# A change to a kernel

A Trainium2 kernel in Tile. Each change is traced through the code before it is run; then its result is given, and at the end why.

## The inputs

From the reference program:

~~~python
D_MODEL = 1024
BATCH = 1
SEQ = 512
DEPTH = 1
D_RNN = 1280
RNN_BLOCKS = 10
RNN_BW = D_RNN // RNN_BLOCKS
CONV_W = 4
LRU_C = 8.0
N_HEADS = 8
HEAD_DIM = 128
D_ATT = N_HEADS * HEAD_DIM
KV_RANK = 256
IDX_HEADS = 8
IDX_DIM = 64
TOPK_MAX = 256
Q_BLOCK = 128
IDX_SCALE = IDX_DIM ** -0.5 * IDX_HEADS ** -0.5
ATT_SCALE = HEAD_DIM ** -0.5
N_GROUPS = 4
EXP_PER_GROUP = 8
N_EXPERTS = N_GROUPS * EXP_PER_GROUP
TOP_K_INNER = 2
D_EXPERT = 512
MOE_BLOCK = 128
N_BRANCH = 2
EPS = 1e-6
SPLITS = (D_RNN, D_RNN, D_ATT, KV_RANK, IDX_HEADS * IDX_DIM, IDX_DIM, IDX_HEADS, N_BRANCH * D_MODEL)
D_IN = sum(SPLITS)
DEPTH_2 = 2
GRID_W = 64
NA_HEADS = 8
NA_HEAD_DIM = 64
NA_WIDTH = NA_HEADS * NA_HEAD_DIM
NA_WIN_ROWS = 8
NA_WIN_COLS = 16
NA_COL_BLOCK = NA_WIN_COLS
NA_KEY_COL_BLOCK = 2 * NA_WIN_COLS
DIFF_HEADS = 4
DIFF_HEAD_DIM = 64
DIFF_QK_WIDTH = DIFF_HEADS * 2 * DIFF_HEAD_DIM
DIFF_V_WIDTH = DIFF_HEADS * 2 * DIFF_HEAD_DIM
MLA_HEADS = 8
MLA_NOPE_DIM = 64
MLA_V_DIM = 64
def setup_inputs(seed=0):
    out = dict(first_inputs(seed))
    for name, value in second_inputs(seed + 1).items():
        if name != "x":
            out[name + "_2"] = value
    return out
def setup_inputs(seed=0):
    import zlib
    import numpy as np
    out = dict(_drawn_inputs(seed))
    spreads = {}
    factors = {'b_mod': 3.206,
     'norm1_g': 5.235,
     'conv_b': 6.79,
     'b_rg_a': 8.0,
     'b_rg_x': 8.0,
     'kv_norm_g': 8.0,
     'norm2_g': 7.306,
     'b_group': 7.373,
     'b_expert': 8.0,
     'final_g': 5.48,
     'b_gate_2': 8.0,
     'na_rpb_2': 8.0,
     'diff_lambda_2': 6.224,
     'diff_subln_g_2': 8.0,
     'mla_q_norm_g_2': 8.0,
     'mla_kv_norm_g_2': 8.0,
     'w_mla_qb_2': 5.013,
     'w_mla_kvb_2': 2.988}
    for name, (base, spread) in spreads.items():
        noise = np.random.default_rng([zlib.crc32(name.encode()), seed]).standard_normal(out[name].shape)
        drawn = base * np.exp(spread * noise) if base else spread * noise
        out[name] = __import__('jax').numpy.asarray(drawn.astype(out[name].dtype))
    for name, factor in factors.items():
        out[name] = (out[name] * factor).astype(out[name].dtype)
    return out
~~~

## The kernel

This version passes the check below. Parts that the changes do not touch are left out, as marked.

~~~python
import math
from contextlib import ExitStack
import numpy as np
import concourse.bass as bass
import concourse.tile as tile
from concourse import mybir
from concourse.bass import ds
F32 = mybir.dt.float32
F32R = mybir.dt.float32r
BF16 = mybir.dt.bfloat16
I32 = mybir.dt.int32
AF = mybir.ActivationFunctionType
OP = mybir.AluOpType
AX = mybir.AxisListType.X
PSUM = bass.MemoryType.PSUM
DRAM = bass.MemoryType.DRAM
T = 512
D = 1024
NEG = -1e30
ALPHA = 4.0 ** 0.25
D_FF = 2816
SHIFT = 20.0
# ... lines 23 to 53 left out
def build(ctx, tc, I, out, dbg=None):
    nc = tc.nc
    V, S, G, PE = nc.vector, nc.scalar, nc.gpsimd, nc.tensor
    cp = ctx.enter_context(tc.tile_pool(name="cp", bufs=1))
    sb = ctx.enter_context(tc.tile_pool(name="sb", bufs=1))
    pp = ctx.enter_context(tc.tile_pool(name="pp", bufs=1, space=PSUM))
    dr = ctx.enter_context(tc.tile_pool(name="dr", bufs=1, space=DRAM))
    load = nc.sync.dma_start
    NB = dict(PG=24, PT=6, SG=5, SA=7, LO=4, RAW=3, WH=3, WL=3, SM=24)
    uid = [0]
    def t_(shape, dt, tag, name):
        uid[0] += 1
        return sb.tile(shape, dt, tag=tag, bufs=NB[tag], name=f"{name}_{uid[0]}")
    def pg(name, dt=F32R, shape=(128, 2, 512)):
        return t_(list(shape), dt, "PG", name)
    def pt_(name, dt=F32R, shape=(128, 2, 512)):
        return t_(list(shape), dt, "PT", name)
    def weave(*streams):
        live = [[g, n, 0] for g, n in streams]
        while live:
            s = min(live, key=lambda e: e[2] / e[1])
            s[2] += 1
            try:
                next(s[0])
            except StopIteration:
                live.remove(s)
# ... lines 80 to 94 left out
    def sg(name, w=512, dt=F32):
        return t_([128, w], dt, "SG", name)
    def sa(name, w=512, dt=F32):
        return t_([128, w], dt, "SA", name)
    def sm(name, w, dt=F32):
        return t_([128, w], dt, "SM", name)
    def mmp(name, tag="mm"):
        uid[0] += 1
        return pp.tile([128, 512], F32, tag=tag, bufs=dict(mm=4, tr=3, po=1)[tag], name=f"{name}_{uid[0]}")
    def trp(name):
        return mmp(name, "tr")
    def const(name, shape, dt=F32):
        return cp.tile(list(shape), dt, name=name)
    def f(ap):
        return ap.bitcast(F32)
    def split(hi, lo, src, eng=None):
        S.copy(hi, src)
        (eng or V).tensor_tensor(lo, src, f(hi), OP.subtract)
    def split_sb(hi, lo, src):
        V.tensor_copy(hi, src)
        V.tensor_tensor(lo, src, f(hi), OP.subtract)
# ... lines 116 to 147 left out
    def rsqrt(v, n):
        y = sm("rsy", n)
        S.activation(y, v, AF.Abs_reciprocal_sqrt)
        t = sm("rst", n)
        V.tensor_tensor(t, y, y, OP.mult)
        V.scalar_tensor_tensor(t, t, -0.5, v, OP.mult, OP.mult)
        V.scalar_tensor_tensor(t, t, 1.5, y, OP.add, OP.mult)
        return t
# ... lines 156 to 170 left out
    def bn_part(src, st=None, j=0, k=1):
        if st is None:
            st = sm("bst", 6 * k)
        V.bn_stats(st[:, 6 * j:6 * j + 6], src)
        return st
    def bn_done(st):
        mv = sm("bmv", 2)
        V.bn_aggr(mv, st.rearrange("p (a b) -> p a b", b=6))
        return mv
    def bn(src, n):
        k = -(-n // 512)
        st = None
        for j in range(k):
            st = bn_part(src[:, j * 512:min(n, j * 512 + 512)], st, j, k)
        return bn_done(st)
    def rms_stat(src, n, eps):
        return rms_of(bn(src, n), eps)
    def rms_of(mv, eps):
        v = sm("msq", 1)
        V.scalar_tensor_tensor(v, mv[:, 0:1], mv[:, 0:1], mv[:, 1:2], OP.mult, OP.add)
        V.tensor_scalar(v, v, eps, None, OP.add)
        return rsqrt(v, 1)
    def ln_stat(mv, v):
        r = rsqrt(v, 1)
        nm = sm("bnm", 1)
        V.scalar_tensor_tensor(nm, mv[:, 0:1], -1.0, r, OP.mult, OP.mult)
        return r, nm
    def transposed(tiles, name, evac):
        w = tiles[0].shape[1]
        for k in range(w // 128):
            b = trp(f"{name}{k}")
            for i in range(4):
                PE.transpose(b[:, i * 128:(i + 1) * 128], tiles[i][:, k * 128:(k + 1) * 128], ident)
            evac(k, b)
    def affine_pages(tiles, gcol, bcol, name):
        pages = []
        def ev(k, b):
            s = sg("aff")
            if bcol is None:
                S.activation(s, b, AF.Copy, scale=gcol[:, k:k + 1])
            else:
                S.activation(s, b, AF.Identity, bias=bcol[:, k:k + 1], scale=gcol[:, k:k + 1])
            p = pg(name)
            split_sb(p[:, 0], p[:, 1], s)
            pages.append(p)
        transposed(tiles, name, ev)
        return pages
    def groups(kt, g):
        n = -(-kt // g)
        base, r = divmod(kt, n)
        o, k = [], 0
        for i in range(n):
            w = base + (1 if i < r else 0)
            o.append((k, w))
            k += w
        return o
    def mm3(ps, l, r, start, stop):
        mmk(ps, [(l, r)], start, stop)
    def mmk(ps, pairs, start, stop):
        for n, (l, r) in enumerate(pairs):
            PE.matmul(ps, l[0], r[1], start=start and n == 0, stop=False)
            PE.matmul(ps, l[1], r[0], start=False, stop=False)
        for n, (l, r) in enumerate(pairs):
            PE.matmul(ps, l[0], r[0], start=False, stop=stop and n == len(pairs) - 1)
    def stacked_k(src, name, view=lambda t: t):
        p = pg(name)
        for m in range(2):
            own, other = slice(64 * m, 64 * m + 64), slice(64 - 64 * m, 128 - 64 * m)
            S.copy(view(p[own, m]), src[own])
            V.tensor_tensor(view(p[other, m]), src[own], f(view(p[own, m])), OP.subtract)
        return p
    def stacked_q(src, name):
        p = pg(name)
        lo = t_([128, 2, 512], F32R, "LO", name)
        for m in range(2):
            own, other = slice(64 * m, 64 * m + 64), slice(64 - 64 * m, 128 - 64 * m)
            S.copy(p[own, m], src[own])
            V.tensor_tensor(lo[own, m], src[own], f(p[own, m]), OP.subtract)
            G.tensor_copy(lo[other, m], f(lo[own, m]))
            G.tensor_copy(p[other, m], f(p[own, m]))
        return p, lo
    def mm_stacked(ps, q, k, m, cols):
        PE.matmul(ps, q[1][:, m, cols], k, start=True, stop=False)
        PE.matmul(ps, q[0][:, m, cols], k, start=False, stop=True)
    class FM:
        def __init__(self, W, xs, base, end, eng=None):
            self.eng = eng
            self.W, self.xs, self.base, self.end = W, xs, base, end
            self.kgs = groups(len(xs), 8)
            self.cur = -1
        def fetch(self, c0):
            gi = (c0 - self.base) // 256
            if gi != self.cur:
# ... lines 264 to 268 left out
                for k0, g in self.kgs:
                    r = t_([128, g, gw], F32, "RAW", "raw")
                    load(r, self.W[k0 * 128:(k0 + g) * 128, g0:g0 + gw].rearrange("(k p) n -> p k n", p=128))
                    self.raws.append(r)
            return c0 - self.g0
        def early(self, cols, name="fm"):
            o = []
            for fm, c0 in cols:
                o0 = fm.fetch(c0)
                hi = t_([128, 8, 128], F32R, "WH", "wh")
                lo = t_([128, 8, 128], F32R, "WL", "wl")
                split(hi, lo, fm.raws[0][:, :, o0:o0 + 128], fm.eng)
                o.append((mmp(name), hi, lo))
            for tk in (slice(0, 256), slice(256, 512)):
                for ps, hi, lo in o:
                    mmk(ps[:, tk], [((hi[:, k], lo[:, k]), (x[:, 0, tk], x[:, 1, tk])) for k, x in enumerate(self.xs)], True, True)
            return [ps for ps, _, _ in o]
        def tile(self, c0, w=128, name="fm"):
            o = self.fetch(c0)
            ps = mmp(name)
            kt = len(self.xs)
            for (k0, g), raw in zip(self.kgs, self.raws):
                hi = t_([128, g, w], F32R, "WH", "wh")
                lo = t_([128, g, w], F32R, "WL", "wl")
                split(hi, lo, raw[:, :, o:o + w], self.eng)
                xs = self.xs[k0:k0 + g]
                mmk(ps[0:w, :], [((hi[:, k], lo[:, k]), (x[:, 0], x[:, 1])) for k, x in enumerate(xs)],
                    k0 == 0, k0 + g == kt)
            return ps
    class TM:
        def __init__(self, kt, W, c0, n, name="tm", lead=0, tail=0):
            self.kt, self.W, self.c0, self.n, self.name, self.lead, self.tail = kt, W, c0, n, name, lead, tail
            gr = 2048 // n
            raws = [(k, min(gr, kt - k)) for k in range(0, kt, gr)] if n == 512 else groups(kt, gr)
            self.pieces = [(k0, k1, g1) for k0, g in raws for k1, g1 in groups(g, 1024 // n)]
            self.size = dict(raws)
            self.raw = {}
            for p in self.pieces[:lead]:
                self.fetch(p[0])
            self.first = None
        def fetch(self, k0):
            n, g = self.n, self.size[k0]
            if k0 not in self.raw:
                self.raw[k0] = t_([128, g, n], F32, "RAW", "raw")
                load(self.raw[k0], self.W[k0 * 128:(k0 + g) * 128, self.c0:self.c0 + n].rearrange("(k p) n -> p k n", p=128))
            return self.raw[k0]
        def piece(self, p, page=None):
            k0, k1, g1 = p
            raw = self.fetch(k0)
            if page is not None:
                hi, lo = page("wh"), page("wl")
            else:
                hi = t_([128, g1, self.n], F32R, "WH", "wh")
                lo = t_([128, g1, self.n], F32R, "WL", "wl")
            split(hi, lo, raw[:, k1:k1 + g1, :])
            return k0 + k1, g1, hi, lo
        def prepare(self):
            if self.first is None:
                self.first = [self.piece(p) for p in self.pieces[:self.lead]]
            return self
        def run(self, xs, evac, nxt=None):
            n, kt = self.n, self.kt
            pss = [None] * 4
            def products(i, k, g, hi, lo):
                if pss[i] is None:
                    pss[i] = mmp(f"{self.name}{i}")
                tk = slice(i * 128, (i + 1) * 128)
                mmk(pss[i][:, 0:n], [((xs[k + m][:, 0, tk], xs[k + m][:, 1, tk]), (hi[:, m], lo[:, m])) for m in range(g)],
                    k == 0, k + g == kt)
            end = len(self.pieces) - self.tail
            self.prepare()
            if self.lead:
                for i in range(4):
# ... lines 342 to 357 left out
    def dense_tm_g(xs, W, c0, n, evac, name="tm", **k):
        yield from TM(len(xs), W, c0, n, name, **k).run(xs, evac)
    def lagging(gen, later, lag=1):
        for _ in gen:
            while len(later) > lag:
                later.pop(0)()
        while later:
            later.pop(0)()
    def dense_tm(*a, **k):
        for _ in dense_tm_g(*a, **k):
            pass
# ... lines 369 to 391 left out
    PLAN = [(1, 1, 1, 1), (0, 0, 0, 0), (1, 1, 0, 0), (1, 1, 1, 1)]
    def mod_weights(j):
        raws = []
        k0 = 0
        while k0 < 8:
            big = PLAN[j][k0 // 2]
            g = 4 if big else 2
            raw = t_([128, g, 2, 256], F32, "RAW" if big else "PT", "raw")
            for t in range(2):
                load(raw[:, :, t], w_mod[k0 * 128:(k0 + g) * 128, t * 1024 + j * 256:t * 1024 + (j + 1) * 256]
# ... lines 402 to 405 left out
    def index_weights(j):
        raw = pg("qiw", F32)
        load(raw, w_in[j * 256:(j + 1) * 256, 3840:4352].rearrange("(k p) n -> p k n", p=128))
        return raw
    def modulation(j, raws):
        acc = sa("macc")
        a2 = acc.rearrange("p (t n) -> p t n", t=2)
        for k in range(8):
            src = raws[k]
            if k == 0:
                V.tensor_scalar(a2, src, csil[:, 0:1], None, OP.mult)
            else:
                V.scalar_tensor_tensor(a2, src, csil[:, k:k + 1], a2, OP.mult, OP.add)
        return acc
    def modulated_input(j, acc):
        ps = trp("modc")
        for m in range(4):
            PE.matmul(ps[:, m:m + 1], acc[:, m * 128:(m + 1) * 128], ones[:, 0:1], start=True, stop=True)
        c2 = slice(2 * j, 2 * j + 2)
        V.tensor_tensor(modc[:, c2], ps[:, 0:2], col["b_mod"][:, c2], OP.add)
# ... lines 426 to 437 left out
    def index_queries(j, raw):
        hi = t_([128, 2, 512], F32R, "WH", "wh")
        lo = t_([128, 2, 512], F32R, "WL", "wl")
        split(hi, lo, raw, G)
        for m in range(4):
            cs = slice(m * 128, m * 128 + 128)
            mmk(qps[m], [((hi[:, t, cs], lo[:, t, cs]), (uT[2 * j + t][:, 0], uT[2 * j + t][:, 1])) for t in range(2)],
                j == 0, j == 3)
# ... lines 446 to 461 left out
    def ev_ckv(i, ps):
        r = rms_stat(ps, 256, 1e-6)
        c = sg("chat", 256)
        S.activation(c, ps, AF.Copy, scale=r)
        chat.append(c)
# ... lines 467 to 469 left out
    ps = fm.tile(4352, 72)
# ... lines 471 to 504 left out
    def top_k(r0, r1):
        for r in range(r0, r1):
            for i in range(1, 4):
                m8 = sm("m8", 8)
                V.max(m8, sel[i])
                V.match_replace(sel[i], m8, sel[i], -3e38)
                yield
        if r1 == 16:
            for i in range(1, 4):
                V.tensor_scalar(sel[i], sel[i], -1e38, NEG, OP.is_gt, OP.mult)
# ... lines 515 to 541 left out
    gate_d = dr.tile([16, 128, 512], F32, name="gate_d")
    gT = []
    def gate(d):
        pga = fma.tile(4424 + 128 * d)
        th = sg("ga")
        S.activation(th, pga, AF.Sigmoid)
        load(gate_d[d], th)
    def rg_first(b, keep):
# ... lines 550 to 555 left out
        ps = fmx.tile(128 * b)
# ... lines 557 to 564 left out
    def rg_gates(b, w2, xc, y, keep):
        wh, wl = w2[:, 0], w2[:, 1]
        pr = trp("rga")
        mm3(pr, (wh[:, 0], wl[:, 0]), (xc[:, 0], xc[:, 1]), True, True)
        pi = trp("rgx")
        mm3(pi, (wh[:, 1], wl[:, 1]), (xc[:, 0], xc[:, 1]), True, True)
        tx = pt_("tx", F32)
        t, gx = tx[:, 0], tx[:, 1]
        S.activation(t, pr, AF.Sigmoid, bias=col["b_rg_a"][:, b:b + 1])
        S.activation(gx, pi, AF.Sigmoid, bias=col["b_rg_x"][:, b:b + 1])
        G.tensor_tensor(gx, gx, y, OP.mult)
        keep.append((b, t, gx))
# ... lines 577 to 595 left out
    def rg_last(b, a, u, gx, y):
# ... lines 597 to 602 left out
        ps = fmg.tile(1280 + 128 * b)
# ... lines 604 to 612 left out
    def rg_lru():
        prev = []
        for g in range(6):
            keep = []
            for n in range(2):
                if g < 5:
# ... lines 619 to 621 left out
                    yield
                if prev:
                    rg_last(*prev[n])
                    yield
                if g < 5:
                    gates()
            if g < 5:
                prev = rg_decay(keep)
                yield
    def chain(*gs):
        for g in gs:
            yield from g
    weave((rg_lru(), 36), (chain(index_scores(), top_k(0, 8)), 50))
    A_d = dr.tile([8, 128, 512], F32, name="A_d")
    fmy = FM(I["w_rnn_out"][0], gT, 0, 1024)
    def branch_a():
        for d in range(8):
            th = sg("ga")
            load(th, gate_d[d])
            pya = fmy.tile(128 * d)
            V.tensor_tensor(th, th, pya, OP.mult)
            load(A_d[d], th)
            yield
    mod_d = dr.tile([4, 1024], F32, name="mod_d")
    def mod_rows(m0, m1):
        for m in range(m0, m1):
# ... lines 648 to 658 left out
            for hf in range(2):
# ... lines 660 to 662 left out
                ps = trp("mrow")
                PE.matmul(ps[0:1, :], ones[:, 0:1], a[:, cs], start=True, stop=True)
                V.tensor_tensor(br[0:1, :], br[0:1, :], ps[0:1, :], OP.add)
                if m == 2:
# ... lines 667 to 679 left out
    P_d = dr.tile([16 * 960], F32, name="P_d")
# ... lines 681 to 685 left out
    E_d = dr.tile([8, 16 * 512 + 64], F32, name="E_d")
# ... lines 687 to 692 left out
    Bd = dr.tile([16, 128, 512], F32, name="Bd")
# ... lines 694 to 698 left out
    for l in range(2):
        lv = sg("lv", 256)
        load(lv, I["diff_lambda_2"][l].rearrange("a b -> (a b)").partition_broadcast(128))
        lp = sg("lp", 128)
        lv4 = lv.rearrange("p (a t b) -> p a t b", a=2, t=2)
# ... lines 704 to 716 left out
    def queries(h):
        ps = fmq.tile(2560 + 128 * h)
        p = pg("qT")
        split(p[:, 0], p[:, 1], ps)
        qT[h] = p
    def gate_b():
        for d in range(10, 16):
            gate(d)
            yield
    att = []
    kv = {}
    def latent_kv(g):
        raw = t_([128, 2, 2, 256], F32, "RAW", "raw")
        for n, nm in enumerate(("w_uk", "w_uv")):
            load(raw[:, n], I[nm][0].rearrange("(k p) h d -> p k (h d)", p=128)[:, :, g * 256:g * 256 + 256])
# ... lines 732 to 735 left out
        for hh in range(2):
            ps = mmp("ak")
            ks = slice(hh * 128, (hh + 1) * 128)
            mmk(ps, [((hi[:, 0, k, ks], lo[:, 0, k, ks]), (cT[k][:, 0], cT[k][:, 1])) for k in range(2)], True, True)
            p = pg("kP")
            split(p[:, 0], p[:, 1], ps)
            kps.append(p)
        for u in range(2):
            ps = mmp("av")
            for m in range(2):
                tk = slice((2 * u + m) * 128, (2 * u + m + 1) * 128)
                mmk(ps[:, m * 256:(m + 1) * 256], [((cT[k][:, 0, tk], cT[k][:, 1, tk]), (hi[:, 1, k], lo[:, 1, k]))
                                                   for k in range(2)], True, True)
            p = pg("vP")
            split(p[:, 0], p[:, 1], ps)
# ... lines 751 to 753 left out
    def att_score(h, i):
# ... lines 755 to 763 left out
        ps = trp("as")
        tk = slice(i * 128, (i + 1) * 128)
        mm3(ps[:, 0:n], (q[:, 0, tk], q[:, 1, tk]), (kP[:, 0, 0:n], kP[:, 1, 0:n]), True, True)
        if i % 2 == 0:
            Pr["bm"] = t_([128, 2, 512], F32, "LO", "bm")
# ... lines 769 to 779 left out
    def att_out(h, j):
        n = 512 - 128 * j
        b = trp("apt")
        for i in range(j, 4):
            PE.transpose(b[:, (i - j) * 128:(i - j + 1) * 128], Pr[h, i][:, j * 128:(j + 1) * 128], ident)
        pt = pt_("pt")
        split(pt[:, 0, 0:n], pt[:, 1, 0:n], b[:, 0:n])
        return lambda: att_products(h, j, pt)
    def att_products(h, j, pt):
        if j == 0:
            Pr["po"] = mmp("ao", "po")
        po, vP = Pr["po"], kv[h // 2][1]
        n = 512 - 128 * j
        hd = slice((h % 2) * 128, (h % 2) * 128 + 128)
        mm3(po[:, j * 128:512], (vP[j][:, 0, hd], vP[j][:, 1, hd]), (pt[:, 0, 0:n], pt[:, 1, 0:n]), j == 0, j == 3)
        if j == 3:
            p = pg("att")
            split(p[:, 0], p[:, 1], po)
            att.append(p)
    weave((pipelined(8, att_score, att_out), 36), (gate_b(), 6), (mod_rows(1, 4), 13))
    fmb = FM(I["w_att_out"][0], att, 0, 1024)
    mT = []
    for d in range(8):
        ps = fmb.tile(128 * d)
        a = sg("A")
        load(a, A_d[d])
        v = sg("mv")
        load(v, gate_d[8 + d])
        V.tensor_tensor(v, v, ps, OP.mult)
        G.tensor_tensor(v, v, a, OP.add)
        p = pg("mT")
        hi, lo = (p[:, n].rearrange("p (c r) -> p r c", r=8) for n in range(2))
        split(hi, lo, v.rearrange("p (r c) -> p r c", r=8))
        mT.append(p)
    def row(name, src):
        t = pg(name, F32, (128, 1024))
        load(t, src.partition_broadcast(128))
        return t
    g1R = row("g1R", mod_d[0])
    carved = [None, 1024]
    def carve(name, shape, dt=F32):
        n = int(np.prod(shape[1:]))
        if carved[1] + n > 1024:
            carved[0], carved[1] = carve_pages.pop(0), 0
        a = carved[0][:, carved[1]:carved[1] + n]
        carved[1] += n
        if len(shape) == 3:
            a = a.rearrange("p (a b) -> p a b", b=shape[2])
        elif len(shape) == 4:
            a = a.rearrange("p (a b c) -> p a b c", b=shape[2], c=shape[3])
        return a if dt == F32 else a.bitcast(dt)
    carve_pages = [pg("carve", F32, (128, 1024))]
    for p in carve_pages:
        G.memset(p[:, 0:1], 0.0)
    h1, h1t = [], []
    xv = I["x"][0].rearrange("(r c) d -> c r d", r=8)
    for i in range(4):
        x = t_([128, 2, 512], F32, "LO", "h1")
        h1t.append(x.rearrange("p t n -> p (t n)"))
        x = [x[:, hf] for hf in range(2)]
        for hf in range(2):
# ... lines 841 to 851 left out
    V.memset(oneb, 1.0)
    sh2R = row("sh2R", mod_d[1])
    sc2R = row("sc2R", mod_d[2])
    u2_d = dr.tile([512, 1024], F32, name="u2_d")
    wge = t_([128, 8, 36], F32, "SG", "wge")
# ... lines 857 to 869 left out
        def ev(i, ps):
            t = sg("mixt")
            V.tensor_tensor(t, ps, g1R[:, cs], OP.mult)
            V.tensor_tensor(h1[i][hf], h1[i][hf], t, OP.add)
            sts[i] = bn_part(h1[i][hf], sts.get(i), hf, 2)
            if hf == 0:
                hss[i] = pt_("u2", F32, (128, 1024))
            G.tensor_tensor(hss[i][:, cs], h1[i][hf], sc2R[:, cs], OP.mult)
            if hf:
                modulated(i)
        return ev
    def modulated(i):
        r = rms_of(bn_done(sts[i]), 1e-6)
        u = hss[i]
        for hf in range(2):
            cs = slice(hf * 512, hf * 512 + 512)
            V.scalar_tensor_tensor(u[:, cs], u[:, cs], r, sh2R[:, cs], OP.mult, OP.add)
        later.append(lambda: logits(i, u))
    def logits(i, u):
# ... lines 889 to 891 left out
        for q in range(2):
# ... lines 893 to 897 left out
            for k in range(4):
                cs = slice(k * 128, k * 128 + 128)
                ks.append(((wgh[:, 4 * q + k], wgl[:, 4 * q + k]), (p[:, 0, cs], p[:, 1, cs])))
        mmk(lg[0:36, i * 128:(i + 1) * 128], ks, True, True)
    for hf in range(2):
        lagging(dense_tm_g(mT, I["w_out"][0], hf * 512, 512, ev_mix(hf), "mix", tail=3 * hf), later, 2)
# ... lines 904 to 912 left out
    def bc(ap, n):
        return ap.unsqueeze(2).to_broadcast([128, 4, n])
    def br(ap, n):
        return ap.unsqueeze(1).to_broadcast([128, 4, n])
    def first_max(vals, n, name, oh):
        mx = carve(name + "m", [128, 4])
        V.tensor_reduce(mx, vals, AX, OP.max)
        V.tensor_tensor(oh, vals, bc(mx, n), OP.is_equal)
        V.tensor_tensor(oh, oh, br(rio[:, 0:n], n), OP.mult)
        ix = carve(name + "i", [128, 4])
        V.tensor_reduce(ix, oh, AX, OP.max)
        V.tensor_tensor(oh, oh, bc(ix, n), OP.is_equal)
        return mx
# ... lines 926 to 957 left out
    CAP = 64
    slot_tiles = [(const(f"tok{n}", [128, w], I32), const(f"ids{n}", [128, w], I32), const(f"gts{n}", [128, w]))
                  for n, w in enumerate((16, 32))]
    def halves(dst, src, paired):
        if not paired:
            return [(dst, src)]
        s2 = src.rearrange("p (j t) -> p t j", t=2)
        return [(dst[0:CAP], s2[0:CAP, 0]), (dst[CAP:128], s2[CAP:128, 1])]
    def slots(tiles, base, paired):
        tok, ids, gt = tiles
# ... lines 968 to 971 left out
        R = pt_("R", F32R, (128, 8, 128))
        n = CAP if paired else 128
        for o in range(0, 128, n):
            V.tensor_tensor(R[:, :, o:o + n], iota[:, 0:n].unsqueeze(1).to_broadcast([128, 8, n]),
# ... lines 976 to 986 left out
        def gates():
            ps = trp("slotg")
            for m in range(8):
                PE.matmul(ps[:, 0:64], R[:, m], payg[:, m // 2, m % 2], start=m == 0, stop=m == 7)
            a = sg("sg", 64)
            V.tensor_copy(a, ps[:, 0:64])
            V.tensor_tensor(a[:, 0:32], a[:, 0:32], a[:, 32:64], OP.add)
            for d, s in halves(gt, a[:, 0:32], paired):
                V.tensor_copy(d, s)
        return tok, ids, gt, gates
    tok0, ids0, gt0, gates0 = slots(slot_tiles[0], 0, True)
    ge = carve("ge", [128, 4, 4])
    V.tensor_tensor(ge, gl, bc(gm, 4), OP.subtract)
    S.activation(ge, ge, AF.Sigmoid, bias=shiftc)
    gw = carve("gw", [128, 4])
    V.tensor_reduce(gw, ge, AX, OP.add)
    gt = carve("gt", [128, 4, 4])
    V.tensor_tensor(gt, ge, goh, OP.mult)
    gs = carve("gs", [128, 4])
    V.tensor_reduce(gs, gt, AX, OP.add)
    V.reciprocal(gw, gw)
    V.tensor_tensor(gw, gw, gs, OP.mult)
    gate = carve("gate", [128, 4, 2])
    ex = carve("ex", [128, 4])
    V.tensor_tensor(ex, m1, m2, OP.subtract)
    for j in range(2):
        S.activation(gate[:, :, j], ex, AF.Sigmoid, scale=1.0 - 2 * j)
        V.tensor_tensor(gate[:, :, j], gate[:, :, j], gw, OP.mult)
    gth = const("gth", [128, 4, 2], F32R)
    gtl = const("gtl", [128, 4, 2], F32R)
    split_sb(gth, gtl, gate)
    for j in range(2):
        for n, val in enumerate((gth, gtl)):
            V.tensor_tensor(payg[:, :, j, 32 * n:32 * n + 32], oh[:, :, j], bc(f(val)[:, :, j], 32), OP.mult)
    gates0()
    def normalizer(gcol, bcol, gvec, bvec, dst):
        gR = row("lng", gvec)
        bR = row("lnb", bvec)
        pages = []
        def norm(i, v, mv, var, later=None):
            r, nm = ln_stat(mv, var)
            if gcol is None:
                eng = V if i == 3 else G
                for cs in (slice(0, 512), slice(512, 1024)):
                    S.activation(v[:, cs], v[:, cs], AF.Identity, bias=nm, scale=r)
                    eng.tensor_tensor(v[:, cs], v[:, cs], gR[:, cs], OP.mult)
                    eng.tensor_tensor(v[:, cs], v[:, cs], bR[:, cs], OP.add)
                    load(dst(i)[:, :, cs], v[:, cs])
                return
            S.activation(v, v, AF.Identity, bias=nm, scale=r)
            if later is None:
                turn(i, v)
            else:
                later.append(lambda: turn(i, v))
        def turn(i, v):
            if not pages:
                pages.extend(pg("xT") for _ in range(8))
            tk = slice(i * 128, (i + 1) * 128)
            for q in range(2):
                b = trp("xt")
                s = sg("xs")
                for k in range(4):
                    PE.transpose(b[:, k * 128:(k + 1) * 128], v[:, (4 * q + k) * 128:(4 * q + k + 1) * 128], ident)
                for k in range(4):
                    kk, c = 4 * q + k, slice(k * 128, k * 128 + 128)
                    S.activation(s[:, c], b[:, c], AF.Identity, bias=bcol[:, kk:kk + 1], scale=gcol[:, kk:kk + 1])
                    split(pages[kk][:, 0, tk], pages[kk][:, 1, tk], s[:, c])
            G.tensor_tensor(v, v, gR, OP.mult)
            G.tensor_tensor(v, v, bR, OP.add)
            load(dst(i), v)
        return norm, pages
    def with_eps(mv, eps):
        v = sm("bvr", 1)
        V.tensor_scalar(v, mv[:, 1:2], eps, None, OP.add)
        return v
    def rows_of(t):
        return lambda i: t[i * 128:(i + 1) * 128, :]
    NG = 2
    xgs = [pg("xg", F32, (128, 1024)) for _ in range(NG)]
    for x in xgs:
        G.memset(x, 0.0)
    def gather(tokc, xg):
        G.indirect_dma_start(out=xg, out_offset=None, in_=u2_d[:, :],
                             in_offset=bass.IndirectOffsetOnAxis(ap=tokc, axis=0), bounds_check=511, oob_is_err=False)
    def hidden(p1, p3):
        hd = sg("hid")
        S.activation(hd, p1, AF.Tanh, scale=0.5)
        V.scalar_tensor_tensor(hd, hd, 1.0, p1, OP.add, OP.mult)
        V.scalar_tensor_tensor(hd, hd, 0.5, p3, OP.mult, OP.mult)
        return hd
    def token_rows(tok, out):
        V.tensor_copy(out[:, 0], tok)
        for i in range(1, 4):
            V.tensor_scalar(out[:, i], out[:, 0], -128.0 * i, None, OP.add)
    def outputs(py, gtc, rows):
        place = sa("place", 512, F32R)
        V.tensor_tensor(place.rearrange("p (i n) -> p i n", n=128), iota[:, 0:128].unsqueeze(1).to_broadcast([128, 4, 128]),
                        rows.unsqueeze(2).to_broadcast([128, 4, 128]), OP.is_equal)
        y = pt_("y", F32, (128, 1024))
        yh = pt_("yh", F32R, (128, 1024))
        yl = pt_("yl", F32R, (128, 1024))
        for m in range(2):
            cs = slice(m * 512, m * 512 + 512)
            V.scalar_tensor_tensor(y[:, cs], py[m], gtc, g2R[:, cs], OP.mult, OP.mult)
            split(yh[:, cs], yl[:, cs], y[:, cs])
        def combine():
            for i in range(4):
                for m in range(2):
                    cs = slice(m * 512, m * 512 + 512)
                    ps = trp("cmb")
                    pl = place[:, i * 128:(i + 1) * 128]
                    PE.matmul(ps, pl, yl[:, cs], start=True, stop=False)
                    PE.matmul(ps, pl, yh[:, cs], start=False, stop=True)
                    V.tensor_tensor(h1[i][m], h1[i][m], ps, OP.add)
                    yield
        return combine()
    def tokens(tokc, xg):
        gather(tokc, xg)
        xh = pt_("xh", F32R, (128, 8, 128))
        xl = pt_("xl", F32R, (128, 8, 128))
        for q in range(2):
            b = trp("xgt")
            for k in range(4):
                PE.transpose(b[:, k * 128:(k + 1) * 128], xg[:, (4 * q + k) * 128:(4 * q + k + 1) * 128], ident)
            split(xh[:, 4 * q:4 * q + 4], xl[:, 4 * q:4 * q + 4], b.rearrange("p (k n) -> p k n", n=128))
        return xh, xl
    def expert_in(W1, W3, xh, xl):
        pss = []
        for W in (W1, W3):
            ps = mmp("e1")
            for q in range(4):
                raw = t_([128, 2, 512], F32, "RAW", "w13")
                load(raw, W[q * 256:(q + 1) * 256, :].rearrange("(k p) n -> p k n", p=128))
                hi = t_([128, 2, 512], F32R, "WH", "wh")
                lo = t_([128, 2, 512], F32R, "WL", "wl")
                split(hi, lo, raw)
                mmk(ps, [((xh[:, 2 * q + k], xl[:, 2 * q + k]), (hi[:, k], lo[:, k])) for k in range(2)],
                    q == 0, q == 3)
            pss.append(ps)
        return hidden(*pss)
    def expert_out(hd, W2):
        b = trp("hdt")
        for k in range(4):
            PE.transpose(b[:, k * 128:(k + 1) * 128], hd[:, k * 128:(k + 1) * 128], ident)
        hp = pt_("hp")
        split(hp[:, 0], hp[:, 1], b)
        py = [mmp("e2") for _ in range(2)]
        for k in range(4):
            raw = t_([128, 1024], F32, "RAW", "w2r")
            load(raw, W2[k * 128:(k + 1) * 128, :])
            hi = t_([128, 1024], F32R, "WH", "wh")
            lo = t_([128, 1024], F32R, "WL", "wl")
            split(hi, lo, raw)
            for m in range(2):
                cs = slice(m * 512, m * 512 + 512)
                ks = slice(k * 128, k * 128 + 128)
                mm3(py[m], (hp[:, 0, ks], hp[:, 1, ks]), (hi[:, cs], lo[:, cs]), k == 0, k == 3)
        return py
    def pair_tokens(j):
        xg = xgs[j % NG]
        gather(tok0[:, j:j + 1], xg)
        xT = pt_("xx", F32, (128, 8, 128))
        cols = xg.rearrange("p (a j) -> p j a", j=8)
        for q in range(2):
            b = trp("xgt")
            for k in range(4):
                PE.transpose(b[:, k * 128:(k + 1) * 128], cols[:, 4 * q + k], ident)
            (V.tensor_copy if q else S.copy)(xT[:, 4 * q:4 * q + 4].rearrange("p k n -> p (k n)"), b)
        return xT
    def both(ps, lhs, rhs, start, stop):
        for h in range(2):
            hs = slice(CAP * h, CAP * h + CAP)
            PE.matmul(ps[hs], lhs[:, hs], rhs[h], start=start, stop=stop)
    def pair_in(j, xT, beside):
        pss = []
        for nm in ("moe_w1", "moe_w3"):
            W = [I[nm][0, 2 * j + h].rearrange("(p a) n -> p a n", a=8) for h in range(2)]
            ps = mmp("e1")
            for q in range(4):
                ws = []
                for h in range(2):
                    raw = t_([128, 2, 512], F32, ("PG", "PG", "WH", "WL")[q], "w13")
                    load(raw, W[h][:, 2 * q:2 * q + 2])
                    ws.append(raw)
                for k in range(2):
                    both(ps, xT[:, 2 * q + k], [w[:, k] for w in ws], q + k == 0, q + k == 4)
                next(beside, None)
            pss.append(ps)
        return hidden(*pss)
    def pair_loads(j):
        W = [I["moe_w2"][0, 2 * j + h].rearrange("(p a) n -> p a n", a=4) for h in range(2)]
        ws = []
        for k in range(4):
            for h in range(2):
                raw = pg("w2r", F32, (128, 1024))
                load(raw, W[h][:, k])
                ws.append(raw)
        return ws
    def pair_out(j, hd, ws):
        b = trp("hdt")
        cols = hd.rearrange("p (a j) -> p j a", j=4)
        for k in range(4):
            PE.transpose(b[:, k * 128:(k + 1) * 128], cols[:, k], ident)
        hp = sg("hp")
        S.copy(hp, b)
        py = [mmp("e2") for _ in range(2)]
        for k in range(4):
            for m in range(2):
                cs = slice(m * 512, m * 512 + 512)
                both(py[m], hp[:, k * 128:k * 128 + 128], [w[:, cs] for w in ws[2 * k:2 * k + 2]], k == 0, k == 3)
        return outputs(py, gt0[:, j:j + 1], rows0[:, :, j])
    def nav_weights(l):
        return TM(8, I["w_in_2"][l], 1024, 512, "nav", lead=3)
    g2R = row("g2R", mod_d[3])
    xres = [dr.tile([512, 1024], F32, name=f"xres{n}") for n in range(4)]
    most = nc.values_load(cnti[0:1, 0:1], min_val=0, max_val=512,
                          skip_runtime_bounds_check_because="a count of at most 512 tokens")
    def more(base):
        with tc.If(most > base):
            tok, ids, gt, gates = slots(slot_tiles[1], base, False)
            gates()
            with tc.For_i(0, 32, 1) as e:
                tk = sm("tkc", 1, I32)
                V.tensor_copy(tk, tok[:, ds(e, 1)])
                gc = sm("gtc", 1)
                V.tensor_copy(gc, gt[:, ds(e, 1)])
                rows = sm("tkr", 4).rearrange("p (i n) -> p i n", n=1)
                token_rows(tk, rows)
                def w(nm):
                    return I[nm][0, ds(e, 1)].rearrange("o k n -> (o k) n")
                hd = expert_in(w("moe_w1"), w("moe_w3"), *tokens(tk, xgs[0]))
                for _ in outputs(expert_out(hd, w("moe_w2")), gc, rows[:, :, 0]):
                    pass
            if base + 128 < T:
                more(base + 128)
    rows0 = const("rows0", [128, 4, 16])
    token_rows(tok0, rows0)
    nav_tm = None
    beside = iter(())
    prev = None
    xs = pair_tokens(0)
    for j in range(17):
        hd = None
        if j < 16:
            hd = pair_in(j, xs, beside)
        if j < 15:
            xs = pair_tokens(j + 1)
        if prev is not None:
            for _ in beside:
                pass
            ws = pair_loads(j - 1)
            if j == 16:
                fgR = row("fgR", I["final_g"])
            beside = pair_out(j - 1, prev, ws)
        prev = hd
    for _ in beside:
        pass
    more(CAP)
    nav_tm = nav_weights(0)
    nav_tm.prepare()
    def softmax_row(ps, scale, dst, n=512):
        mx = sm("mx", 1)
        V.tensor_reduce(mx, ps, AX, OP.max)
        V.tensor_scalar(mx, mx, -scale, -SHIFT, OP.mult, OP.add)
        su = sm("su", 1)
        S.activation(dst, ps, AF.Sigmoid, bias=mx, scale=scale, accum_out=su)
        V.reciprocal(su, su)
        return su
    def p_transposed(Ps, j, name):
        b = trp(name)
        for i in range(4):
            PE.transpose(b[:, i * 128:(i + 1) * 128], Ps[i][:, j * 128:(j + 1) * 128], ident)
        p = pt_("pt")
        split(p[:, 0], p[:, 1], b)
        return p
    def rope_rows(t, sl, half, tab, nh, i0, ni):
        x1 = t[:, :, :, sl:sl + half]
        x2 = t[:, :, :, sl + half:sl + 2 * half]
        cs = tab[:, 0, i0:i0 + ni].unsqueeze(2).to_broadcast([128, ni, nh, half])
        sn = tab[:, 1, i0:i0 + ni].unsqueeze(2).to_broadcast([128, ni, nh, half])
        w = ni * nh * half
        tmp = [sg(f"rp{k}", w).rearrange("p (i h d) -> p i h d", i=ni, h=nh) for k in range(2)]
        V.tensor_tensor(tmp[0], x2, sn, OP.mult)
        V.tensor_tensor(tmp[1], x1, sn, OP.mult)
# ... lines 1271 to 1274 left out
    def layer(l, xT, nav_tm, x_in, x_mid, x_out):
        w_in2 = I["w_in_2"][l]
        m_d = dr.tile([8, 128, 512], F32, name=f"m_d{l}")
        t_d = dr.tile([24, 128, 512], F32, name=f"t_d{l}")
# ... lines 1279 to 1281 left out
        def na_qk(j):
            ps = fq.tile(128 * j)
            naq.append(stacked_q(ps, "naq"))
            ps = fk.tile(512 + 128 * j)
            nak.append(stacked_k(ps.rearrange("p (c r) -> p c r", r=8), "nak", lambda t: t.rearrange("p (r c) -> p c r", c=64)))
        nav = {}
        def ev_nav(i, ps):
            p = pg("nav")
            split(p[:, 0], p[:, 1], ps)
            nav[i * 128] = p
        for _ in nav_tm.run(xT, ev_nav):
            pass
        for o in (64, 192, 320):
# ... lines 1295 to 1300 left out
        def na_score(u, _):
# ... lines 1302 to 1313 left out
            for m in range(2):
                n = 2 * n2 + m
                ks = min(max(16 * n - 8, 0), 32)
                tk = slice(n * 128, n * 128 + 128)
                mm_stacked(ps3[:, m], q, kv[:, :, ks:ks + 32], h % 2, tk)
                off = (16, 8, 8, 0)[n]
                bv = bt.rearrange("p (r c) -> p r c", c=64)[:, :, off:off + 32]
# ... lines 1321 to 1330 left out
            P = sa("naP")
# ... lines 1332 to 1335 left out
        def na_av(u, _):
            b = trp("napt")
            for c in range(4):
                PE.transpose(b[:, c * 128:(c + 1) * 128], nP[u][:, c * 128:(c + 1) * 128], ident)
            pt = pt_("napt")
            split(pt[:, 0], pt[:, 1], b)
            return lambda: na_products(u, pt)
        def na_products(u, pt):
# ... lines 1344 to 1348 left out
            for m in range(2):
                n = 2 * n2 + m
                ks = min(max(16 * n - 8, 0), 32) * 8
                mmk(po[0:64, n * 128:(n + 1) * 128],
                    [((nav[ks + 128 * c][:, 0, hc], nav[ks + 128 * c][:, 1, hc]),
                      (pt[:, 0, (2 * m + c) * 128:(2 * m + c + 1) * 128],
                       pt[:, 1, (2 * m + c) * 128:(2 * m + c + 1) * 128])) for c in range(2)], True, True)
            if n2:
                if h % 2 == 0:
# ... lines 1358 to 1365 left out
        def gate(b, d):
            ps = fgs[b].tile(3744 + 1024 * b + 128 * d)
            th = sg("bg")
            c = l * 24 + b * 8 + d
            S.activation(th, ps, AF.Sigmoid, bias=col["b_gate"][:, c:c + 1])
            return th
        def gates(b, dst, ds_=range(8)):
            for d in ds_:
                load(t_d[dst + d], gate(b, d))
                yield
        def branch(b, xs, src, mT=None):
            fb = FM(I["w_branch_2"][l, b], xs, 0, 1024)
            for d in range(8):
                th = sg("tl")
                load(th, t_d[src + d])
                pb = fb.tile(128 * d)
# ... lines 1382 to 1399 left out
                def ev_df(i, ps, t4=t4):
                    S.copy(t4[i], ps)
# ... lines 1402 to 1405 left out
                def ev_t(k, b, pages=pages, nm=nm):
                    pages.append(stacked_q(b, nm) if nm == "dfq" else stacked_k(b, nm))
# ... lines 1408 to 1410 left out
            def ev_dv(i, ps):
                p = pg("dfv")
                split(p[:, 0], p[:, 1], ps)
                dfv.append(p)
# ... lines 1415 to 1418 left out
        def df_score(h, i):
            q, kk = qk[0][h], qk[1][h]
            tk = slice(i * 128, (i + 1) * 128)
            if i % 2 == 0:
                dP[h, i // 2] = pt_("dfP", F32)
            es = []
            for m in range(2):
                ps = trp("dfs")
                mm_stacked(ps, q, kk[:, m], m, tk)
                e = sa("dfe") if m else dP[h, i // 2][:, i % 2]
                su = softmax_row(ps, 0.125, e)
# ... lines 1430 to 1434 left out
        def df_av(h, j):
            pt = p_transposed([dP[h, i // 2][:, i % 2] for i in range(4)], j, "dfpt")
            return lambda: df_products(h, j, pt)
        def df_products(h, j, pt):
            if j == 0:
                dP["po"] = mmp("dfo", "po")
            po = dP["po"]
            hc = slice(h * 128, h * 128 + 128)
            mm3(po, (dfv[j][:, 0, hc], dfv[j][:, 1, hc]), (pt[:, 0], pt[:, 1]), j == 0, j == 3)
            if j == 3:
                sq = sa("dfsq")
                S.activation(sq, po, AF.Square)
                o = sa("dfoc")
                S.copy(o, po)
                return lambda: df_norm(o, sq)
        def df_norm(o, sq):
            pm = trp("dfm")
            PE.matmul(pm, ones, sq, start=True, stop=True)
            V.tensor_scalar(sq, pm, 1.0 / 128, 1e-6, OP.mult, OP.add)
            y = sa("dfr")
# ... lines 1455 to 1463 left out
        def mla_project_q(filler):
            chat = []
            def ev_cq(i, ps):
                r = rms_stat(ps, 384, 1e-6)
                c = sg("cq", 384)
                S.activation(c, ps, AF.Copy, scale=r)
                chat.append(c)
            yield from dense_tm_g(xT, w_in2, 3072, 384, ev_cq, "mcq")
            next(filler)
            yield
            lat["cqT"] = affine_pages(chat, col["qng"][:, 3 * l:3 * l + 3], None, "cqT")
# ... lines 1475 to 1478 left out
            def ev_ckv(i, ps):
                r = rms_stat(ps[:, 0:256], 256, 1e-6)
                c = sg("ckv", 256)
                S.activation(c, ps[:, 0:256], AF.Copy, scale=r)
                chat2.append(c)
                S.copy(krt[:, i * 32:(i + 1) * 32], ps[:, 256:288])
# ... lines 1485 to 1498 left out
        def mla_kv():
# ... lines 1500 to 1502 left out
            for tt in (1, 0):
                raw = t_([128, 2, 8, 64], F32, "RAW", "raw")
                for k in range(2):
                    load(raw[:, k], wkv[:, k, tt])
# ... lines 1507 to 1509 left out
                for i in range(4):
                    ps = mmp("mkv")
                    tk = slice(i * 128, (i + 1) * 128)
                    for k in range(2):
                        if tt:
                            mm3(ps, (ckT[k][:, 0, tk], ckT[k][:, 1, tk]), (hi[:, k], lo[:, k]), k == 0, k == 1)
                        else:
                            mm3(ps, (hi[:, k, tk], lo[:, k, tk]), (ckT[k][:, 0], ckT[k][:, 1]), k == 0, k == 1)
                    if tt:
                        p = pg("mv", shape=(128, 8, 2, 64))
# ... lines 1520 to 1526 left out
        def mla_q(hg):
            qbs = [pg("qb", F32, (128, 2, 384)) for _ in range(2)]
            qb = [qbs[i // 2][:, i % 2] for i in range(4)]
            def ev_qb(i, ps):
                S.copy(qb[i], ps)
            yield from dense_tm_g(lat["cqT"], I["w_mla_qb_2"][l], hg * 384, 384, ev_qb, "qb")
            for i in range(2):
                rope_rows(qbs[i].rearrange("p i (h d) -> p i h d", d=96), 64, 16, rope16, 4, 2 * i, 2)
            lat["qb", hg] = qb
            yield
        mla_out = []
        mP = {}
        def mla_qk(h):
            krP, kf4, qb = lat["krP"], lat["kf"], lat["qb", h // 4]
            b = trp("qbt")
            for j in range(4):
                PE.transpose(b[0:96, j * 128:(j + 1) * 128], qb[j][:, (h % 4) * 96:(h % 4 + 1) * 96], ident)
            q = pt_("mq")
            split(q[0:96, 0], q[0:96, 1], b[0:96])
            kk = pt_("mk")
            load(f(kk[0:64]), f(kf4[h // 2][64 * (h % 2):64 * (h % 2) + 64]))
            load(f(kk[64:96]), f(krP[64:96]))
            mP["qk", h] = q, kk
        def mla_score(h, i):
# ... lines 1551 to 1554 left out
            q, kk = mP["qk", h]
            tk = slice(i * 128, (i + 1) * 128)
            ps = mmp("ms")
            mm3(ps, (q[0:96, 0, tk], q[0:96, 1, tk]), (kk[0:96, 0], kk[0:96, 1]), True, True)
            if i % 2 == 0:
                mP["e"] = t_([128, 2, 512], F32, "LO", "me")
# ... lines 1561 to 1567 left out
        def mla_av(h, j):
            pt = p_transposed([mP[h, i] for i in range(4)], j, "mpt")
            return lambda: mla_products(h, j, pt)
        def mla_products(h, j, pt):
# ... lines 1572 to 1574 left out
            def small():
                PE.matmul(po[0:64], mv[j][:, h, 0], pt[:, 1], start=False, stop=False)
            if j:
                small()
# ... lines 1579 to 1603 left out
        def residual(xs, W, src, name, norm, nxt=None):
# ... lines 1605 to 1611 left out
                def ev(i, ps, cs=cs, hf=hf):
                    v = vs[i]
                    V.scalar_tensor_tensor(v[:, cs], v[:, cs], ALPHA, ps, OP.mult, OP.add)
                    sts[i] = bn_part(v[:, cs], sts.get(i), hf, 2)
                    if hf:
                        mv = bn_done(sts[i])
                        norm(i, v, mv, with_eps(mv, 1e-5), later)
# ... lines 1619 to 1627 left out
        for j in range(22):
            pgt = first.pop(0) if j < 2 else fgt.tile(128 * j)
# ... lines 1630 to 1632 left out
            pup = first.pop(0) if j < 1 else fup.tile(D_FF + 128 * j)
# ... lines 1634 to 1638 left out
        if l == 0:
            return xT, residual(hid, I["w_ffn_out_2"][l], x_mid, "ffo", norm, nxt=lambda: nav_weights(1))
        residual(hid, I["w_ffn_out_2"][l], x_mid, "ffo", norm)
    lat0 = {}
    norm, xT = normalizer(col["ln_in_g"], col["ln_in_b"], I["ln_in_g_2"], I["ln_in_b_2"], rows_of(xres[0]))
    for i in range(4):
# ... lines 1645 to 1647 left out
        S.activation(sq, a, AF.Square, accum_out=ms)
        V.tensor_tensor(a, a, fgR, OP.mult)
        mv = bn(a, 1024)
        v = sm("msq", 1)
        V.tensor_scalar(v, ms, 1e-5 / 1024, 1e-11, OP.mult, OP.add)
        V.tensor_tensor(v, v, mv[:, 1:2], OP.add)
        norm(i, a, mv, v)
    xT, nav_tm = layer(0, xT, nav_tm, xres[0], xres[1], rows_of(xres[2]))
    o4 = out.rearrange("o (r c) d -> c (o r) d", r=8)
    layer(1, xT, nav_tm, xres[2], xres[3], lambda i: o4[16 * i:16 * i + 16])
_NAMES = ['x', 'c', 'w_mod', 'b_mod', 'norm1_g', 'w_in', 'conv_w', 'conv_b', 'w_rg_a', 'b_rg_a', 'w_rg_x', 'b_rg_x',
          'lru_lambda', 'kv_norm_g', 'w_uk', 'w_uv', 'w_rnn_out', 'w_att_out', 'w_out', 'norm2_g', 'w_group', 'b_group',
          'w_expert', 'b_expert', 'moe_w1', 'moe_w3', 'moe_w2', 'final_g', 'ln_in_g_2', 'ln_in_b_2', 'w_in_2', 'b_gate_2',
          'na_rpb_2', 'diff_lambda_2', 'diff_subln_g_2', 'mla_q_norm_g_2', 'mla_kv_norm_g_2', 'w_mla_qb_2',
          'w_mla_kvb_2', 'w_branch_2', 'w_out_2', 'ln1_g_2', 'ln1_b_2', 'w_ffn_in_2', 'w_ffn_out_2', 'ln2_g_2', 'ln2_b_2']
def kernel(**inputs):
    import concourse.bacc as _bacc
    from concourse.bass_utils import run_bass_kernel_spmd as _run
    nc = _bacc.Bacc("TRN2", target_bir_lowering=False, num_devices=1, dynamic_dma_scratch_size=4096)
    arrays, aps = {}, {}
    def add(key, a):
        a = np.ascontiguousarray(a)
        arrays[f"in_{key}_dram"] = a
        aps[key] = nc.dram_tensor(f"in_{key}_dram", a.shape, mybir.dt.from_np(a.dtype), kind="ExternalInput").ap()
# ... lines 1672 to 1675 left out
    out = nc.dram_tensor("out_0_dram", (1, T, D), F32, kind="ExternalOutput").ap()
# ... lines 1677 to 1681 left out
~~~

## The check

Each version is built for the chip and then run in the instruction-level simulator with its race detector on. The run must end, and the outputs must be finite and agree with the reference within bounds. A version can fail by a data race, a semaphore race, a deadlock, NaN or inf, wrong values, a read of memory that it has not written, or a refusal by the build. The simulator fills memory that was never written with NaN and refuses most reads of bytes that still belong to an earlier tile. Tile gives a tile its slot at its first write; tiles of one tag take their slots in the order in which the code first writes them, while other ready work may be reordered; a deadlock over slots is found when the kernel is built.

## Change 1, to the kernel above

~~~diff
--- before.py
+++ after.py
@@ -811,9 +811,11 @@
         hi, lo = (p[:, n].rearrange("p (c r) -> p r c", r=8) for n in range(2))
         split(hi, lo, v.rearrange("p (r c) -> p r c", r=8))
         mT.append(p)
-    def row(name, src):
+    def row(name, src, pinned=False):
         t = pg(name, F32, (128, 1024))
-        load(t, src.partition_broadcast(128))
+        ins = load(t, src.partition_broadcast(128))
+        if pinned:
+            tc.keep_in_program_order(ins)
         return t
     g1R = row("g1R", mod_d[0])
     carved = [None, 1024]
@@ -1020,8 +1022,8 @@
             V.tensor_tensor(payg[:, :, j, 32 * n:32 * n + 32], oh[:, :, j], bc(f(val)[:, :, j], 32), OP.mult)
     gates0()
     def normalizer(gcol, bcol, gvec, bvec, dst):
-        gR = row("lng", gvec)
-        bR = row("lnb", bvec)
+        gR = row("lng", gvec, True)
+        bR = row("lnb", bvec, True)
         pages = []
         def norm(i, v, mv, var, later=None):
             r, nm = ln_stat(mv, var)
@@ -1142,9 +1144,10 @@
                 ks = slice(k * 128, k * 128 + 128)
                 mm3(py[m], (hp[:, 0, ks], hp[:, 1, ks]), (hi[:, cs], lo[:, cs]), k == 0, k == 3)
         return py
+    def pair_gather(j):
+        gather(tok0[:, j:j + 1], xgs[j % NG])
     def pair_tokens(j):
         xg = xgs[j % NG]
-        gather(tok0[:, j:j + 1], xg)
         xT = pt_("xx", F32, (128, 8, 128))
         cols = xg.rearrange("p (a j) -> p j a", j=8)
         for q in range(2):
@@ -1214,7 +1217,7 @@
                 token_rows(tk, rows)
                 def w(nm):
                     return I[nm][0, ds(e, 1)].rearrange("o k n -> (o k) n")
-                hd = expert_in(w("moe_w1"), w("moe_w3"), *tokens(tk, xgs[0]))
+                hd = expert_in(w("moe_w1"), w("moe_w3"), *tokens(tk, xgs[1]))
                 for _ in outputs(expert_out(hd, w("moe_w2")), gc, rows[:, :, 0]):
                     pass
             if base + 128 < T:
@@ -1224,6 +1227,9 @@
     nav_tm = None
     beside = iter(())
     prev = None
+    pair_gather(0)
+    more(CAP)
+    pair_gather(1)
     xs = pair_tokens(0)
     for j in range(17):
         hd = None
@@ -1231,19 +1237,18 @@
             hd = pair_in(j, xs, beside)
         if j < 15:
             xs = pair_tokens(j + 1)
+        if j < 14:
+            pair_gather(j + 2)
+        if j == 16:
+            fgR = row("fgR", I["final_g"])
+            nav_tm = nav_weights(0).prepare()
         if prev is not None:
             for _ in beside:
                 pass
-            ws = pair_loads(j - 1)
-            if j == 16:
-                fgR = row("fgR", I["final_g"])
-            beside = pair_out(j - 1, prev, ws)
+            beside = pair_out(j - 1, prev, pair_loads(j - 1))
         prev = hd
     for _ in beside:
         pass
-    more(CAP)
-    nav_tm = nav_weights(0)
-    nav_tm.prepare()
     def softmax_row(ps, scale, dst, n=512):
         mx = sm("mx", 1)
         V.tensor_reduce(mx, ps, AX, OP.max)
~~~

### Trace

1. Hunks in order.
- `row` gains `pinned`; it keeps the load's instruction and calls `tc.keep_in_program_order(ins)`. Tag PG, SP queue.
- `normalizer` pins the `gR` and `bR` loads.
- The gather moves out of `pair_tokens` into `pair_gather(j)`, writing `xgs[j % 2]` from `u2_d` by `tok0[:, j]`.
- The overflow loop in `more` gathers into `xgs[1]` instead of `xgs[0]`.
- `more(CAP)` moves ahead of the expert loop, between `pair_gather(0)` and `pair_gather(1)`. Gathers run two pairs ahead. `fgR` and `nav_weights(0).prepare()` move to the top of trip j=16, ahead of `pair_loads(15)` and `pair_out(15)`. Tags RAW, WH, WL, PG, PT, SG, SA, SM, mm, tr.

2. `keep_in_program_order`. The name is new to the printed code, and the Trainium skill does not say what it does. It is applied to a load that reads an input row and writes a fresh PG tile. The data and shape are unchanged. The first `normalizer` call comes after the expert loop, so these loads are traced after the moved `prepare` and the last combine. No printed line shows a refusal; the builder's handling stays an open risk, not a finding.

3. Gather and read order on `xgs`, by trace order.
- Prologue: gather(0) to xgs[0]; `more`; gather(1) to xgs[1]; `pair_tokens(0)` reads xgs[0].
- j=0: `pair_tokens(1)` reads xgs[1], which holds pair 1; then `pair_gather(2)` writes xgs[0], whose reader `pair_tokens(0)` was traced earlier.
- j=7: `pair_tokens(8)` reads xgs[0], written by gather(8) at j=6; gather(9) writes xgs[1] after `pair_tokens(7)` at j=6.
- j=13: `pair_tokens(14)` reads xgs[0]; gather(15) to xgs[1]. j=14: `pair_tokens(15)` reads xgs[1]; `if j < 14` stops the gathers at column 15 of the 16 in `tok0`.
Each pair is read before its buffer is gathered into again, and Tile tracks both accesses on the same tile. Rows skipped by `bounds_check=511` keep the `G.memset(x, 0.0)` zeros or an older token: finite and written.

4. `more(CAP)` moved forward. Does it clobber pair 0? It gathers into `xgs[1]`, and `pair_gather(1)` follows the block, so xgs[0] is untouched and xgs[1] is refilled. Are its inputs written? `g2R`, `most`, `h1` and `u2_d` are all traced above the call; `slot_tiles[1]` is written by `slots` inside the block. It adds into `h1[i][m]` by `V.tensor_tensor(h1[i][m], h1[i][m], ps, OP.add)`; only the order of fp32 additions changes. At the call no WH, WL, RAW or mm tile of the expert loop is live, since `pair_in(0)` comes later, so the block finds those slots. Parts of `slots` are left out.

5. The moved `prepare`. `nav_weights(0)` is `TM(8, ..., 1024, 512, "nav", lead=3)`.
- `gr = 2048 // 512 = 4`; raws are (0,4) and (4,4); `groups(4, 2)` gives pieces (0,0,2), (0,2,2), (4,0,2), (4,2,2).
- The constructor fetches raw 0 and raw 4: two RAW slots of 3. `prepare` splits three pieces: three WH and three WL, all of `WH=3, WL=3`.
- These tiles are last read in `nav_tm.run` of layer 0, so all six slots stay held from the top of j=16 until then. Raw 4 stays held for the fourth piece.
Question: does anything traced between the prepare and `nav_tm.run`, on which `run` depends, need a WH or WL slot?
- `pair_in` uses WH for q=2 and WL for q=3, but its last call is j=15, before the prepare. Those tiles are freed by the `both` matmuls of pair 15, which need `xT` of pair 15, an mm slot and nothing from nav.
- The mm slots at `pair_in(15)`: two `e1` plus the two `py` of pair 13, which the `y[:, cs]` lines of `outputs` read and release; 4 of 4 at most.
- After the prepare: the drain of `beside` (combine of pair 14: tag tr, SA `place`, PT), `pair_loads(15)` (8 PG), `pair_out(15)` (tr, SG, mm, SA, PT), the last combine, then `normalizer` and `turn` (PG, tr, SG, SM). None names WH, WL or RAW.
- `more` does use RAW, WH and WL in `expert_in` and `expert_out`, and it now stands before the loop, so it no longer falls inside that interval. Had it stayed after the loop it would have found no WH slot; the hunk that moves it closes this.
- `run` is partly left out. The fourth piece is split there, once the lead pieces are consumed by `products`.

6. Queue neighbours. The nav loads on SP now precede `pair_loads(15)`. They need RAW slots, last used by `more` or by the mix dense stage, both long finished, so they cannot hold the queue for a later instruction. The three `split` calls put `S.copy` on ScalarE and `tensor_tensor` on VectorE ahead of the combine adds of pair 14. Each waits for a WH or WL slot from `pair_in(15)`. In trace order the four `next(beside)` steps per weight inside `pair_in(15)` interleave combine(13) with those matmuls, and all come before the splits, so the waits point backwards only. A correction on the drain: `pair_out(14)` is traced at j=15 after `pair_in(15)`, so its eight combine steps all run in the drain of j=16; they depend on `py` of pair 14 and tr slots, not on the splits.

7. PG count. `fgR` is allocated before the eight `w2r` tiles of pair 15 instead of after them. Printed long-lived PG tiles: the carve page, two `xgs`, `g2R`, `fgR`: five. Add eight `w2r` of pair 14 still being read and eight of pair 15: 21 of 24. `pair_in` q=0,1 tiles are finished by then. In the steady trips the gather uses no new tile. A shortage would only make a load wait for matmuls traced earlier. After the loop `gR`, `bR` and eight `xT` pages join: 15 at most with `xgs`. No tag or size grows, so SBUF space is unchanged.

8. Removed pieces. The trailing `more(CAP)` block acted as a discrete scheduling unit between the loop and the normalizer. With or without it the `lng` and `lnb` loads, which depend on nothing, could be taken early and occupy PG slots; tiles of one tag are first written in code order, and the pin addresses the same thing. The readers of `h1` after the loop are still ordered behind the combine adds by Tile's tracking of the `LO` tiles.

9. Weighing. No printed line gives a certain fault. The riskiest new access is `pair_gather(j + 2)` overwriting `xgs[j % 2]`, closed by `xs = pair_tokens(j + 1)` and the earlier `pair_tokens(j)` being traced before it. The riskiest slot hold is the three WH and WL tiles of the prepare, closed by `if j < 16` on `pair_in` and by the move of `more`. What remains possible: a build refusal over `keep_in_program_order`, or a slot deadlock from the unseen builder handling of tiles around the `If`. The forecast is a pass.

Verdict before the run: it passes the check (chance of passing: 72 in 100).

### Result

The version passed the check. It also gave the right result on a Trainium2 chip.

## Why change 1 passed

A near version deadlocked:

~~~text
DeadlockException: Deadlock detected!
Tile raw_2154_9905 (needed by I-9906, InstDMACopy from kernel.py::271) is waiting for a slot of tag 'RAW' of pool 'sb' (bufs=3); all of that tag's slots are held by raw_1781_8301, raw_1782_8303, raw_2148_9864.
Tile rb_1783_8306 (needed by I-8305, BassTileConditionalBlock from kernel.py::1207) is waiting for a slot of tag 'SG' of pool 'sb' (bufs=5); only 1 of that tag's slots is held (by hid_1747_8195), but this control-flow block can't start until as many are free as its body uses.
If the tiles on a line above must be live at the same time, raise bufs= for their tag or give some of them another tag.
[cut]
~~~

From that version to this one (the hunks that bear on the fault; 4 others are left out):

~~~diff
--- before.py
+++ after.py
@@ -1227,4 +1228,7 @@
     beside = iter(())
     prev = None
+    pair_gather(0)
+    more(CAP)
+    pair_gather(1)
     xs = pair_tokens(0)
     for j in range(17):
@@ -1234,15 +1238,14 @@
         if j < 15:
             xs = pair_tokens(j + 1)
+        if j < 14:
+            pair_gather(j + 2)
+        if j == 16:
+            fgR = row("fgR", I["final_g"])
+            nav_tm = nav_weights(0).prepare()
         if prev is not None:
             for _ in beside:
                 pass
-            ws = pair_loads(j - 1)
-            if j == 16:
-                fgR = row("fgR", I["final_g"])
-                nav_tm = nav_weights(0)
-                more(CAP)
-            beside = pair_out(j - 1, prev, ws)
+            beside = pair_out(j - 1, prev, pair_loads(j - 1))
         prev = hd
-    nav_tm.prepare()
     for _ in beside:
         pass
~~~

The deciding place is where `more(CAP)` stands against `pair_out(15)` and the nav weights. Per the near version's message, a control-flow block cannot start until as many slots of a tag are free as its body uses; that rule comes from the message. The near version traced `nav_tm = nav_weights(0)` and then `more(CAP)` inside trip j=16, before `pair_out(15)`. There `hd` of pair 15 is still live: the message names `hid_1747_8195` holding one SG slot of 5 while the block waits. That tile is freed only by `pair_out`, traced after the block. `raw_1781_8301` and `raw_1782_8303` are numbered directly before the block's `rb_1783_8306`, which fits the two raws of the nav constructor. Their splits in `prepare()` first write WH and WL tiles, which come in code order after the WH and WL tiles of the block, so with the block stuck they are not released, and a later load in `fetch` finds RAW full.

This version calls `more(CAP)` between `pair_gather(0)` and `pair_gather(1)`, when no `hid` tile and no nav tile exists; `prepare()` comes at j=16, after the last `pair_in`. The gather into `xgs[1]` keeps pair 0 in `xgs[0]` intact. The kernel before the change was protected by order as well: `more(CAP)` after the last drain, `nav_weights(0)` after it. `more` after the loop with the early prepare: not run. The runs do not show whether the body of the `If` executed.

The trace in hindsight. The forecast was right. Steps 4 and 5 decided it, though they checked WH, WL, RAW and mm at the `If` and never SG, the tag on which the near version's block waited. Step 5's mm count holds: `pair_out(14)` is traced after `pair_in(15)`, so the latest `py` there are pair 13's. Step 7's 15 holds for the time when the `xT` pages exist: they are written from `h1` after the last combine, and so after every read of the `w2r` tiles of pair 15. Before that, `gR` and `bR` beside both sets of `w2r` would make 23 of 24. The doubt over `keep_in_program_order` is settled: it builds. Steps 4 and 5 rested on left-out `slots` and `run`.

To carry over. When a `tc.If` block or a weight prefetch is moved, list every tile live at the block's entry, tag by tag, including short-lived ones such as SG. Any such tile whose reader is traced after the block can starve the block of the slots its body uses.
